# A change to a kernel

A Trainium2 kernel in Tile for eight cores. Each change is traced through the code before it is run; then its result is given, and at the end why.

## The inputs

From the reference program:

~~~python
D_MODEL = 1024
BATCH = 1
SEQ = 256
DEPTH = 2
CTX_LEN = 256
GRID_W = 64
N_EVEN = (DEPTH + 1) // 2
N_ODD = DEPTH // 2
RMS_EPS = 1e-6
ADA_STD = 0.5 * D_MODEL ** -0.5
A_HEADS = 4
A_DK = 128
A_DV = 128
A_CHUNK = 64
A_WIDTH = A_HEADS * A_DV
B_GROUPS = 4
B_CH = 128
B_CHUNK = 128
B_WIDTH = B_GROUPS * B_CH
MIX_WIDTH = A_WIDTH + B_WIDTH
EVEN_IN = 3 * A_HEADS * A_DK + 2 * A_WIDTH + 2 * B_WIDTH
C_HEADS = 8
C_NOPE = 128
C_ROPE = 64
C_V = 128
C_QRANK = 384
C_KVRANK = 256
C_IN = C_QRANK + C_KVRANK + C_ROPE
Q_BLOCK = 128
ROPE_THETA = 10000.0
ATTN_SCALE = (C_NOPE + C_ROPE) ** -0.5
M_GROUPS = 4
M_PER_GROUP = 8
M_EXPERTS = M_GROUPS * M_PER_GROUP
M_TOPK = 2
M_FF = 512
M_ROWS = 256
kernel_name = 'hybrid_hgrn2_gmlp_mla_hmoe_dit'
_drawn_inputs = setup_float32
def setup_float32(seed: int = 0) -> dict:
    key = jax.random.key(0)
    ks = iter(jax.random.split(key, 32))
    nrm = lambda shape, s: jax.random.normal(next(ks), shape, jnp.float32) * s
    gain = lambda shape: 1.0 + nrm(shape, 0.01)
    D = D_MODEL
    return {
        'x': nrm((BATCH, SEQ, D), 1.0),
        'c': nrm((BATCH, D), 1.0),
        'ctx': nrm((BATCH, CTX_LEN, D), 1.0),
        'c_ctx': nrm((D,), 1.0),
        'ada_w': nrm((DEPTH, D, 6 * D), ADA_STD),
        'ada_b': nrm((DEPTH, 6 * D), 0.01),
        'norm_mix_g': gain((DEPTH, D)),
        'norm_ffn_g': gain((DEPTH, D)),
        'ev_w_in': nrm((N_EVEN, D, EVEN_IN), D ** -0.5),
        'ev_lb_logits': nrm((N_EVEN + 1, A_HEADS * A_DK), 0.1),
        'ev_onorm_g': gain((N_EVEN, A_DV)),
        'ev_sgu_g': gain((N_EVEN, B_WIDTH)),
        'ev_w_s': nrm((N_EVEN, B_GROUPS, B_CHUNK, B_CHUNK), B_CHUNK ** -0.5),
        'ev_b_s': 1.0 + nrm((N_EVEN, B_GROUPS, B_CHUNK), 0.01),
        'ev_w_out': nrm((N_EVEN, MIX_WIDTH, D), MIX_WIDTH ** -0.5),
        'od_w_in': nrm((N_ODD, D, C_IN), D ** -0.5),
        'od_q_norm_g': gain((N_ODD, C_QRANK)),
        'od_w_uq': nrm((N_ODD, C_QRANK, C_HEADS * (C_NOPE + C_ROPE)), C_QRANK ** -0.5),
        'od_kv_norm_g': gain((N_ODD, C_KVRANK)),
        'od_w_ukv': nrm((N_ODD, C_KVRANK, C_HEADS * (C_NOPE + C_V)), C_KVRANK ** -0.5),
        'od_w_out': nrm((N_ODD, C_HEADS * C_V, D), (C_HEADS * C_V) ** -0.5),
        'moe_w_r1': nrm((DEPTH, D, M_GROUPS), D ** -0.5),
        'moe_b_r1': nrm((DEPTH, M_GROUPS), 0.01),
        'moe_w_r2': nrm((DEPTH, M_GROUPS, D, M_PER_GROUP), D ** -0.5),
        'moe_b_r2': nrm((DEPTH, M_GROUPS, M_PER_GROUP), 0.01),
        'moe_w_gu': nrm((DEPTH, M_EXPERTS, D, 2 * M_FF), D ** -0.5),
        'moe_w_dn': nrm((DEPTH, M_EXPERTS, M_FF, D), M_FF ** -0.5),
        'final_g': gain((D,)),
    }
def setup_float32(seed=0):
    import zlib
    import numpy as np
    out = dict(_drawn_inputs(seed))
    spreads = {}
    factors = {'ctx': 2.858,
     'ada_b': 3.233,
     'norm_mix_g': 6.736,
     'norm_ffn_g': 5.628,
     'ev_lb_logits': 3.142,
     'ev_onorm_g': 8.0,
     'ev_sgu_g': 8.0,
     'ev_b_s': 8.0,
     'od_q_norm_g': 22.312,
     'od_kv_norm_g': 37.821,
     'moe_b_r1': 7.78,
     'moe_b_r2': 8.0,
     'final_g': 38.539}
    for name, (base, spread) in spreads.items():
        noise = np.random.default_rng([zlib.crc32(name.encode()), seed]).standard_normal(out[name].shape)
        drawn = base * np.exp(spread * noise) if base else spread * noise
        out[name] = __import__('jax').numpy.asarray(drawn.astype(out[name].dtype))
    for name, factor in factors.items():
        out[name] = (out[name] * factor).astype(out[name].dtype)
    return out
def setup_inputs():
    return {k: jnp.asarray(v).astype(jnp.bfloat16) for k, v in setup_float32(0).items()}
~~~

## The kernel

This version passes the check below. Parts that the changes do not touch are left out, as marked.

~~~python
import concourse.tile as tile, concourse.bass as bass
from concourse import mybir
import numpy as np
import ml_dtypes
dt = mybir.dt
A = mybir.AluOpType
F = mybir.ActivationFunctionType
f32, bf = dt.float32, dt.bfloat16
AX = mybir.AxisListType
DBG = None
E8 = ("core_a", "core_b", "hbm")
RG = [list(range(8))]
EPS = 1e-6
def input_shard_spec():
    return {
        "ada_w": (None, None, E8),
        "ada_b": (None, E8),
        "moe_w_gu": (None, E8, None, None),
        "moe_w_dn": (None, E8, None, None),
    }
def _const_tables():
    eye = np.eye(128, dtype=np.float32)
# ... lines 23 to 29 left out
    iota = np.tile(np.arange(1, 65, dtype=np.float32)[None], (128, 1))
# ... lines 31 to 49 left out
    for p in range(8):
# ... lines 51 to 53 left out
        if st == 0:
            core[p, :64, 4:68] = cos[:, 64 * q:64 * q + 64]
            core[p, :64, 68:132] = sin[:, 64 * q:64 * q + 64]
        else:
            core[p, :64, 4:68] = 1
    return big.astype(ml_dtypes.bfloat16), rope, core
def kernel(tc, ins, outs):
    nc = tc.nc
    V, S, G, T, D = nc.vector, nc.scalar, nc.gpsimd, nc.tensor, nc.sync
    def dbg(n, ap):
        if DBG is None:
            return
        d = nc.dram_tensor("dbg_" + n, list(ap.shape), ap.dtype)
        DBG[n] = "dbg_" + n
        D.dma_start(out=d[:], in_=ap)
    pid = nc.partition_id()
    head = pid // 2
    st = pid % 2
    blk = pid // 4
    half = (pid // 2) % 2
    from contextlib import ExitStack
    es = ExitStack()
    with es:
        sb = es.enter_context(tc.tile_pool(name="sb", bufs=1))
        ps = es.enter_context(tc.tile_pool(name="ps", bufs=8, space=bass.MemoryType.PSUM))
        wpool = es.enter_context(tc.tile_pool(name="wp", bufs=4))
        def P(name, shape=(128, 512), dtype=f32):
            return ps.tile(list(shape), dtype, name=name, tag="b")
        def heat(n, w=512):
            hp = P("heat")
            for _ in range(n):
                T.matmul(hp[:, 0:w], identb, bigb[:, 0:w], start=True, stop=True)
        def bcast(dst, src, pattern, **kw):
            with tc.collective(replica_groups=RG, shared_outs=[dst[:]], sems=1) as cc:
                (recv,) = cc.sems
                inc = cc.remote_dma_broadcast_einops(dst[:], src[:], remote_sem=recv, **{kw.get("k", "repeat"): pattern})
                cc.wait_inc(recv, inc, acquire=[dst[:]])
        tb, trope, tcore = _const_tables()
        NB = tb.shape[1]
        bigb = sb.tile([128, NB], bf, name="bigb")
        big = sb.tile([128, NB], f32, name="big")
        corec = sb.tile([128, 132], f32, name="corec")
        vecA = sb.tile([28, 128], bf, name="vecA")
        vecB = sb.tile([50, 128], bf, name="vecB")
        ident = big[:, 0:128]
        mfwd = big[:, 128:256]
        mrev = big[:, 256:384]
        identb = bigb[:, 0:128]
        upperb = bigb[:, 384:512]
        iota = big[:, 512:576]
        m8 = big[:, 576:592].rearrange("p (a b) -> p a b", a=2)
        hmask = big[:, 592:594]
        vt = sb.tile([128, 94], f32, name="vt")
        cm = sb.tile([128, 8, 4], bf, name="cm")
        fx = corec[:, 0:1]
        xT = sb.tile([128, 8, 64], f32, name="xT")
        wro = [sb.tile([128, 8, 36], bf, name=f"wro{l}") for l in range(2)]
        rbias = [sb.tile([64, 36], bf, name=f"rbias{l}") for l in range(2)]
        modall = [sb.tile([128, 48, 2], f32, name=f"modall{l}") for l in range(2)]
        modown = [sb.tile([128, 48], f32, name=f"modown{l}") for l in range(2)]
        e0 = ExitStack()
        s0w = e0.enter_context(tc.tile_pool(name="s0", bufs=1))
        eA = ExitStack()
        sA = eA.enter_context(tc.tile_pool(name="sA", bufs=1))
        xt = sA.tile([128, 2, 1024], bf, name="xt")
        xo = s0w.tile([64, 1024], bf, name="xo")
        adaw = [sA.tile([128, 8, 768], bf, name="adaw0"), None]
        def ld_split(dst, src, nsp, eng=None):
            K = dst.shape[1]
            w = K // nsp
            for i in range(nsp):
                (eng or D).dma_start(out=dst[:, i * w:(i + 1) * w], in_=src[:, i * w:(i + 1) * w])
        def gate(t, ev, n):
            st_ = t.shape[1] // n
            G.tensor_copy(t[0:1, 0:t.shape[1]:st_, 0:1].rearrange("p a b -> p (a b)"), ev[0:1, 0:n])
        D.dma_start(out=vecA[0:8, :], in_=ins["c"][0].rearrange("(k p) -> k p", p=128))
        S.dma_start(out=vecA[8:16, :], in_=ins["c_ctx"][:].rearrange("(k p) -> k p", p=128))
        S.dma_start(out=vecA[16:28, :], in_=ins["ada_b"][:, :].rearrange("l (k p) -> (l k) p", p=128))
        S.dma_start(out=corec[:], in_=nc.inline_tensor(tcore, name="tcore")[bass.ds(pid, 1)].rearrange("a p f -> p (a f)"))
        D.dma_start(out=bigb[:], in_=nc.inline_tensor(tb, name="tb")[:])
        adaw_src = ins["ada_w"][0].rearrange("(k p) n -> p k n", p=128)
        D.dma_start(out=adaw[0][:, 0:4], in_=adaw_src[:, 0:4])
        D.dma_start(out=adaw[0][:, 4:8], in_=adaw_src[:, 4:8])
        with tc.If(st < 1) as cmp:
            D.dma_start(out=xt[:], in_=ins["x"][0].rearrange("(t p) d -> p t d", p=128))
        with cmp.Else():
            D.dma_start(out=xt[:], in_=ins["ctx"][0].rearrange("(t p) d -> p t d", p=128))
        ones = sb.tile([128, 128], f32, name="ones")
        G.memset(ones[:], 1.0)
        warm = sb.tile([1, 2], f32, name="warm")
        S.activation(warm[:], ones[0:1, 0:2], F.Tanh)
        mhalf = sb.tile([128, 4], f32, name="mhalf")
        G.memset(mhalf[:], -0.5)
        S.dma_start(out=vecB[34:50, :], in_=ins["norm_mix_g"][:, :].rearrange("l (k p) -> (l k) p", p=128))
        S.dma_start(out=vecB[24:26, :], in_=ins["ev_lb_logits"][:, bass.ds(head * 128, 128)])
        S.dma_start(out=vecB[31:32, :], in_=ins["ev_onorm_g"][:, :])
        S.dma_start(out=vecB[32:34, :], in_=ins["ev_sgu_g"][0][bass.ds(half * 256, 256)].rearrange("(k p) -> k p", p=128))
        S.dma_start(out=vecB[0:16, :], in_=ins["norm_ffn_g"][:, :].rearrange("l (k p) -> (l k) p", p=128))
        S.dma_start(out=vecB[16:24, :], in_=ins["final_g"][:].rearrange("(k p) -> k p", p=128))
        S.dma_start(out=vecB[26:29, :], in_=ins["od_q_norm_g"][0].rearrange("(k p) -> k p", p=128))
        S.dma_start(out=vecB[29:31, :], in_=ins["od_kv_norm_g"][0].rearrange("(k p) -> k p", p=128))
        hx = sb.tile([64, 2], f32, name="hx")
        G.memset(hx[:, 0:1], 0.5)
        G.tensor_scalar(hx[:, 1:2], corec[0:64, 0:1], 0.5, None, A.mult)
        onesb = sb.tile([128, 128], bf, name="onesb")
        G.memset(onesb[:], 1.0)
        rmask = []
        for i, zc in enumerate((0, 63)):
            rm = s0w.tile([128, 4, 64], f32, name=f"rmask{i}")
            G.memset(rm[:], 1.0)
            G.memset(rm[:, :, zc:zc + 1], 0.0)
            rmask.append(rm[:].rearrange("p a b -> p (a b)"))
        V.tensor_copy(big[:], bigb[:])
        win = ins["ev_w_in"][0]
        def wld(dst, off, n):
            D.dma_start(out=dst, in_=win[:, bass.ds(off, n)].rearrange("(k p) n -> p k n", p=128))
        wf1 = s0w.tile([128, 8, 128], bf, name="wf1")
        wf2 = s0w.tile([128, 8, 128], bf, name="wf2")
        wig = s0w.tile([128, 8, 256], bf, name="wig")
        wq = s0w.tile([128, 8, 128], bf, name="wq")
        wv = s0w.tile([128, 8, 512], bf, name="wv")
        wu = s0w.tile([128, 8, 256], bf, name="wu")
        wld(wf1[:], head * 128 + 512, 128)
        wld(wf2[:], head * 128 + 1024, 128)
        pv = P("pv", (128, 28), bf)
        T.transpose(pv[:], vecA[:], identb[:28, :28])
        V.tensor_copy(vt[:, 0:28], pv[:])
        cs = s0w.tile([128, 16], f32, name="cs")
        S.activation(cs[:], vt[:, 0:16], F.Tanh, scale=0.5)
        V.scalar_tensor_tensor(cs[:], cs[:], 1.0, vt[:, 0:16], A.add, A.mult)
        V.tensor_scalar(cs[:], cs[:], 0.5, None, A.mult)
        csv = cs[:].rearrange("p (s k) -> p k s", s=2)
        V.tensor_copy(cm[:, :, 0:2], csv)
        V.tensor_tensor(cm[:, :, 2:4], csv, cm[:, :, 0:2], A.subtract)
        ss = s0w.tile([128, 2], f32, name="ss")
        junk = sA.tile([128, 1024], bf, name="junk")
        junk2 = sA.tile([128, 1024], bf, name="junk2")
        S.activation(junk[:], xt[:, 0, :], F.Square, accum_out=ss[:, 0:1])
        V.scalar_tensor_tensor(junk2[:], xt[:, 1, :], 1.0, xt[:, 1, :], A.mult, A.mult, accum_out=ss[:, 1:2])
        rs = s0w.tile([128, 2], f32, name="rs")
        V.tensor_scalar(rs[:], ss[:], 1.0 / 1024, EPS, A.mult, A.add)
        G.tensor_tensor(rs[:], rs[:], mhalf[:, 0:2], A.pow)
        dgh = sA.tile([128, 2, 128], bf, name="dgh")
        dgl = sA.tile([128, 2, 128], bf, name="dgl")
        for t in range(2):
            V.tensor_scalar(dgh[:, t, :], ident, rs[:, t:t + 1], None, A.mult)
            V.scalar_tensor_tensor(dgl[:, t, :], ident, rs[:, t:t + 1], dgh[:, t, :], A.mult, A.subtract)
        def adaln(l):
            pa = P(f"pa{l}", (128, 6, 4))
            for p in range(6):
                for k in range(8):
                    T.matmul(pa[:, p, :], adaw[l][:, k, p * 128:(p + 1) * 128], cm[:, k, :], start=(k == 0), stop=(k == 7))
            ml = sb.tile([128, 6, 2], f32, name=f"ml{l}")
            V.tensor_tensor(ml[:], pa[:, :, 0:2], vt[:, 16 + 6 * l:22 + 6 * l].unsqueeze(2).broadcast_to([128, 6, 2]), A.add)
            V.tensor_tensor(ml[:], pa[:, :, 2:4], ml[:], A.add)
            return ml
        def adaln_ex(l, ml):
            ma = modall[l]
            with tc.collective(replica_groups=RG, shared_outs=[ma[:]], sems=1) as cc:
                (recv,) = cc.sems
                inc = cc.remote_dma_broadcast_einops(ma[:].rearrange("p (r k) s -> p r (k s)", r=8), ml[:].rearrange("p k s -> p (k s)"), remote_sem=recv, repeat="R p f -> S p R f")
                cc.wait_inc(recv, inc, acquire=[ma[:]])
            V.tensor_copy(modown[l][:], ma[:, :, bass.ds(st, 1)].rearrange("p a b -> p (a b)"))
        heat(6)
        ml0 = adaln(0)
        adaln_ex(0, ml0)
        def gate2(ap):
            G.tensor_copy(ap, ml0[0:1, 0:ap.shape[-1], 0])
        wsr = s0w.tile([128, 2, 128], bf, name="wsr")
        bsb = s0w.tile([128, 2, 128], bf, name="bsb")
# ... lines 224 to 229 left out
        gate2(xo[0:1, 0:1])
        wld(wig[:, :, 0:128], head * 128 + 1536, 128)
        wld(wig[:, :, 128:256], head * 128 + 2048, 128)
        wld(wq[:], head * 128, 128)
        wld(wv[:, :, 0:256], half * 256 + 3072, 256)
        wld(wv[:, :, 256:512], (half * -256) + 3328, 256)
        wld(wu[:], half * 256 + 2560, 256)
        D.dma_start(out=wsr[:], in_=ins["ev_w_s"][0][bass.ds(half * 2, 2)].rearrange("g t s -> t g s"))
        D.dma_start(out=bsb[:], in_=ins["ev_b_s"][0][bass.ds(half * 2, 2)].rearrange("(o g) t -> o g t", o=1).broadcast_to([128, 2, 128]))
        with tc.If(st < 1) as cmp:
            D.dma_start(out=xo[:], in_=ins["x"][0][bass.ds(head * 64, 64), :])
        with cmp.Else():
            D.dma_start(out=xo[:], in_=ins["ctx"][0][bass.ds(head * 64, 64), :])
        wo = sb.tile([128, 8, 1024], bf, name="wo", tag="wo")
        gate(wo, modown[0], 4)
        ld_split(wo, ins["ev_w_out"][0].rearrange("(k p) n -> p k n", p=128), 4)
        def ld_router(l):
            D.dma_start(out=wro[l][:, :, 0:4], in_=ins["moe_w_r1"][l].rearrange("(k p) n -> p k n", p=128))
            for g in range(4):
                D.dma_start(out=wro[l][:, :, 4 + 8 * g:12 + 8 * g], in_=ins["moe_w_r2"][l][g].rearrange("(k p) n -> p k n", p=128))
            D.dma_start(out=rbias[l][:, 0:4], in_=ins["moe_b_r1"][l:l + 1, :].broadcast_to([64, 4]))
            D.dma_start(out=rbias[l][:, 4:36], in_=ins["moe_b_r2"][l:l + 1].rearrange("o g e -> o (g e)").broadcast_to([64, 32]))
        G.tensor_copy(wro[0][0:1, 0, 0:36:4], modown[0][0:1, 0:9])
        ld_router(0)
        moew = {}
        scrA = wpool.tile([128, 4096], f32, name="scrA", tag="gu")
        scrB = wpool.tile([128, 4, 2, 256], f32, name="scrB", tag="dn")
        def load_exp(l, e, ev=None):
            g_ = wpool.tile([128, 8, 1024], bf, name=f"gu{l}{e}", tag="gu")
            d_ = wpool.tile([128, 4, 1024], bf, name=f"dn{l}{e}", tag="dn")
            if ev is not None:
                gate(g_, ev, 4)
                gate(d_, ev, 2)
            ld_split(g_, ins["moe_w_gu"][l, e].rearrange("(k p) n -> p k n", p=128), 4)
            ld_split(d_, ins["moe_w_dn"][l, e].rearrange("(k p) n -> p k n", p=128), 2)
            moew[l, e] = (g_, d_)
        load_exp(0, 0, modown[0])
        pvB = P("pvB", (128, 50), bf)
        T.transpose(pvB[:], vecB[:], identb[:50, :50])
        V.tensor_copy(vt[:, 44:94], pvB[:])
        gs0 = s0w.tile([128, 8], f32, name="gs0")
        V.scalar_tensor_tensor(gs0[:], modown[0][:, 8:16], 1.0, vt[:, 78:86], A.add, A.mult)
        hTh = s0w.tile([128, 8, 256], bf, name="hTh")
        hTl = s0w.tile([128, 8, 256], bf, name="hTl")
        htmp = [sA.tile([128, 2, 256], f32, name=f"htmp{i}") for i in range(4)]
        for kp in range(4):
            ph = P(f"ph{kp}", (128, 2, 256))
            for kk_ in range(2):
                k = 2 * kp + kk_
                for t in range(2):
                    o_ = ph[:, kk_, t * 128:(t + 1) * 128]
                    T.matmul(o_, xt[:, t, k * 128:(k + 1) * 128], dgh[:, t, :], start=True, stop=False)
                    T.matmul(o_, xt[:, t, k * 128:(k + 1) * 128], dgl[:, t, :], start=False, stop=True)
            ht = htmp[kp]
            for kk_ in range(2):
                k = 2 * kp + kk_
                S.activation(hTh[:, k, :], ph[:, kk_, :], F.Identity, bias=modown[0][:, k:k + 1], scale=gs0[:, k:k + 1])
                if kp == 2:
                    S.activation(ht[:, kk_, :], ph[:, kk_, :], F.Identity, bias=modown[0][:, k:k + 1], scale=gs0[:, k:k + 1])
                    continue
                V.tensor_scalar(ht[:, kk_, :], ph[:, kk_, :], gs0[:, k:k + 1], modown[0][:, k:k + 1], A.mult, A.add)
            (G if kp < 2 else V).tensor_tensor(hTl[:, 2 * kp:2 * kp + 2, :], ht[:], hTh[:, 2 * kp:2 * kp + 2, :], A.subtract)
        hT = (hTh, hTl)
        hb = [s0w.tile([128, 8, 128], bf, name=f"hb{i}") for i in range(2)]
        eA.close()
        eB = ExitStack()
        s0 = eB.enter_context(tc.tile_pool(name="sB", bufs=1, reuse_waits="tile"))
        def acc(out, lhs, rhs, K, hl=2, k0=0):
            n = K * hl
            i = 0
            for z in range(hl):
                for k in range(k0, k0 + K):
                    T.matmul(out, lhs(k, z), rhs(k, z), start=(i == 0), stop=(i == n - 1))
                    i += 1
        pf = P("pf", (128, 2, 256))
        for i, w in enumerate((wf1, wf2)):
            acc(pf[:, i, :], lambda k, z: w[:, k, :], lambda k, z: hT[z][:, k, :], 8)
        th, lf, kk, bb = (scrB[:, i_] for i_ in range(4))
        S.activation(th, pf[:], F.Tanh, scale=0.5)
        lbv = s0.tile([128, 4], f32, name="lbv")
        V.tensor_tensor(lbv[:, 0:1], vt[:, 68:69], vt[:, 69:70], A.subtract)
        S.activation(lbv[:, 1:2], lbv[:, 0:1], F.Tanh, scale=0.5)
        V.tensor_scalar(lbv[:, 2:3], lbv[:, 1:2], -0.25, 0.25, A.mult, A.add)
        V.tensor_scalar(lbv[:, 3:4], lbv[:, 1:2], 0.25, 0.75, A.mult, A.add)
        B1, A1 = lbv[:, 2:3], lbv[:, 3:4]
        nB1 = s0.tile([128, 1], f32, name="nB1")
        V.tensor_scalar(nB1[:], B1, -1.0, None, A.mult)
        onh = s0.tile([128, 1], f32, name="onh")
        V.tensor_scalar(onh[:], vt[:, 75:76], 0.5, None, A.mult)
        vv = s0.tile([128, 2, 128], f32, name="vv")
        sg = s0.tile([128, 2, 128], f32, name="sg")
        tg = s0.tile([128, 2, 128], f32, name="tg")
        pi = P("pi", (128, 2, 256))
        for t in range(2):
            acc(pi[:, t, :], lambda k, z: hT[z][:, k, t * 128:128 + t * 128], lambda k, z: wig[:, k, :], 8)
        S.activation(tg[:], pi[:, :, 128:256], F.Tanh, scale=0.5)
        S.copy(vv[:], pi[:, :, 0:128])
        V.scalar_tensor_tensor(sg[:], tg[:], 1.0, pi[:, :, 128:256], A.add, A.mult)
        pq = P("pq", (128, 256))
        acc(pq[:], lambda k, z: wq[:, k, :], lambda k, z: hT[z][:, k, :], 8)
        V.tensor_copy(hb[0][:], hTh[:, :, bass.ds(blk * 128, 128)])
        V.tensor_copy(hb[1][:], hTl[:, :, bass.ds(blk * 128, 128)])
        pvv = P("pvv")
        acc(pvv[:], lambda k, z: hb[z][:, k, :], lambda k, z: wv[:, k, :], 8)
        pu = P("pu", (128, 2, 128))
        for g in range(2):
            acc(pu[:, g, :], lambda k, z: wu[:, k, g * 128:(g + 1) * 128], lambda k, z: hb[z][:, k, :], 8)
        S.activation(lf, th, F.Ln, bias=A1, scale=B1)
        V.tensor_scalar(kk, th, nB1[:], B1, A.mult, A.add)
        V.tensor_tensor_scan(bb[:, 0, :], rmask[0], lf[:, 0, :], 0.0, A.mult, A.add)
        V.tensor_tensor_scan(bb[:, 1, ::-1], rmask[1][:, ::-1], lf[:, 1, ::-1], 0.0, A.mult, A.add)
        enb = s0.tile([128, 2, 256], f32, name="enb")
        eb = s0.tile([128, 2, 256], f32, name="eb")
        for i in range(2):
            S.activation(enb[:, i, :], bb[:, i, :], F.Exp, scale=-1.0)
            S.activation(eb[:, i, :], bb[:, i, :], F.Exp)
        qT = s0.tile([128, 2, 2, 64], f32, name="qT")
        S.copy(qT[:].rearrange("p t c x -> p (t c x)"), pq[:])
        gv = s0.tile([128, 512], f32, name="gv")
        S.activation(gv[:], pvv[:], F.Gelu_apprx_tanh)
        uT = s0.tile([128, 2, 128], f32, name="uT")
        S.activation(uT[:], pu[:], F.Gelu_apprx_tanh)
        OF = ((0, 64, 63, 0), (64, 0, 0, 1))
        kd, qc, DD, ktT = [], [], [], []
        ptt = P("ptt", (128, 2, 2, 128))
        for i in range(2):
# ... lines 356 to 358 left out
            kd_ = s0.tile([128, 2, 2, 64], f32, name=f"kd{i}")
            V.tensor_tensor(kd_[:].rearrange("p t c x -> p (t c x)"), kk[:, i, :], enb[:, i, :], A.mult)
            d_ = s0.tile([128, 2, 2], f32, name=f"dd{i}")
            V.tensor_copy(d_[:, :, s_:s_ + 1], eb4[:, :, s_, dl:dl + 1])
            V.tensor_tensor(d_[:, :, f_:f_ + 1], eb4[:, :, f_, dl:dl + 1], eb4[:, :, s_, dl:dl + 1], A.mult)
            kl = s0.tile([128, 2, 2, 64], f32, name=f"kl{i}")
# ... lines 365 to 367 left out
            kT_ = s0.tile([128, 2, 128], f32, name=f"ktT{i}")
            S.copy(kT_[:], ptt[:, i])
            ktT.append(kT_)
            kd.append(kd_[:].rearrange("p t c x -> p (t c x)"))
            DD.append([d_[:, t, f_:f_ + 1] for t in range(2)])
        pS = [P(f"pS{i}", (128, 2, 128)) for i in range(2)]
        Sst = s0.tile([128, 2, 128], f32, name="Sst")
        dsc = s0.tile([128, 2, 128], f32, name="dsc")
        for i in range(2):
# ... lines 377 to 380 left out
            V.tensor_tensor(Sst[:, i, :], Sst[:, i, :], pS[i][:, 1 - t1, :], A.add)
            S.copy(dsc[:, i, :], pS[i][:, t1, :])
        snd = s0.tile([128, 4, 2, 2, 64], bf, name="snd")
        hrv = s0.tile([128, 8, 128], bf, name="hrv")
        Srv = scrA[:, 0:2048].rearrange("p (r f) -> p r f", r=8)
        grv = scrA[:, 2048:4096].bitcast(bf).rearrange("p (r f) -> p r f", r=8)
        mixT = s0.tile([128, 8, 2, 64], bf, name="mixT")
        with tc.collective(replica_groups=RG, shared_outs=[Srv, grv, hrv[:]], sems=3) as cc:
# ... lines 389 to 391 left out
            for i in range(2):
                o1, o2, dl, t1 = OF[i]
                cA, cB, cC = (0, 1, 2) if i == 0 else (2, 1, 0)
                f_, s_ = o1 // 64, o2 // 64
                eb4 = eb[:, i, :].rearrange("p (t c x) -> p t c x", t=2, c=2)
                q_ = s0.tile([128, 2, 3, 64], f32, name=f"qc{i}")
# ... lines 398 to 402 left out
            for i in range(2):
                o1, o2, dl, t1 = OF[i]
                cA, cB, cC = (0, 1, 2) if i == 0 else (2, 1, 0)
                msk = mfwd if i == 0 else mrev
                psc = P(f"psc{i}", (128, 2, 192))
                for t in range(2):
                    T.matmul(psc[:, t, :], kd[i][:, t * 128:(t + 1) * 128], qc[i][:, t].rearrange("p c x -> p (c x)"), start=True, stop=True)
                sT = s0.tile([128, 2, 128], f32, name=f"sT{i}")
# ... lines 411 to 420 left out
            bst = s0.tile([128, 6], f32, name="bst")
            bag = s0.tile([128, 2], f32, name="bag")
            V.bn_stats(bst[:], gv[:])
            V.bn_aggr(bag[:], bst[:])
            lrs = s0.tile([128, 1], f32, name="lrs")
            V.tensor_scalar(lrs[:], bag[:, 1:2], EPS, None, A.add)
            G.tensor_tensor(lrs[:], lrs[:], mhalf[:, 0:1], A.pow)
            vn = s0.tile([128, 256], f32, name="vn")
# ... lines 429 to 432 left out
            wsT = s0.tile([128, 2, 128], f32, name="wsT")
# ... lines 434 to 437 left out
            gm = s0.tile([128, 2, 128], f32, name="gm")
# ... lines 439 to 441 left out
            gmz = s0.tile([128, 2, 2, 128], bf, name="gmz")
            S.copy(gmz[:, 0], gm[:])
            V.tensor_tensor(gmz[:, 1], gm[:], gmz[:, 0], A.subtract)
            incG = cc.remote_dma_broadcast_einops(grv, gmz[:].rearrange("p z g t -> p (z g t)"), remote_sem=semG, repeat="R p f -> S p R f")
            cc.wait_inc(semG, incG, acquire=[grv])
            S0 = s0.tile([128, 2, 128], f32, name="S0")
            V.tensor_scalar(S0[:].rearrange("p i v -> p (i v)"), Srv.rearrange("p (h s) f -> p h s f", s=2)[:, bass.ds(head, 1), 1, :].rearrange("p h f -> p (h f)"), fx, None, A.mult)
            S1 = s0.tile([128, 2, 128], f32, name="S1")
            for i in range(2):
                t1 = OF[i][3]
                V.scalar_tensor_tensor(S1[:, i, :], S0[:, i, :], DD[i][t1], dsc[:, i, :], A.mult, A.add)
            for t in range(2):
                for i in range(2):
                    qi = qc[i][:, t, 1:3] if i == 0 else qc[i][:, t, 0:2]
                    T.matmul(po[t][:], qi.rearrange("p c x -> p (c x)"), (S0 if t == OF[i][3] else S1)[:, i, :], start=False, stop=(i == 1))
            oss = s0.tile([128, 2], f32, name="oss")
            og = s0.tile([128, 2, 128], f32, name="og")
# ... lines 459 to 467 left out
            for s_ in range(2):
                S.activation(snd[:, :, s_, 0, :], pot[:], F.Copy, scale=onh[:])
            for s_ in range(2):
                V.scalar_tensor_tensor(snd[:, :, s_, 1, :], pot[:], onh[:], snd[:, :, s_, 0, :], A.mult, A.subtract)
            incH = cc.remote_dma_broadcast_einops(hrv[:], snd[:].rearrange("p q s c t -> p (q s) (c t)"), remote_sem=semH, rearrange="R p S f -> S p R f")
            cc.wait_inc(semH, incH, acquire=[hrv[:]])
        e_x = sb.tile([128, 8, 64], f32, name="tmpx")
        def resid(xv, pyv, l, g, sl=slice(0, 8)):
            n_ = sl.stop - sl.start
            gate_ = modown[l][:, g * 8 + sl.start:g * 8 + sl.stop].unsqueeze(2).broadcast_to([128, n_, 64])
            V.tensor_tensor(e_x[:, sl], pyv, gate_, A.mult)
            V.tensor_tensor(xv[:, sl], xv[:, sl], e_x[:, sl], A.add)
        pxt = P("pxt", (128, 8, 64), bf)
        for k in range(8):
            T.transpose(pxt[:, k, :], xo[:, k * 128:(k + 1) * 128], identb[:64, :64])
        S.copy(xT[:], pxt[:])
        g6 = grv.rearrange("p (a b s) (z g t) -> p a b s z g t", a=2, b=2, z=2, g=2)
        for b in range(2):
            for g in range(2):
                V.tensor_copy(mixT[:, 4 + 2 * b + g], g6[:, bass.ds(blk, 1), b, bass.ds(st, 1), :, g, bass.ds(half * 64, 64)].rearrange("p a s z t -> p (a s z) t"))
        pyg = P("pyg", (128, 8, 64))
        for d in range(8):
            acc(pyg[:, d, :], lambda k, z: wo[:, k, d * 128:(d + 1) * 128], lambda k, z: mixT[:, k, z, :], 4, 2, 4)
        S.copy(mixT[:, 0:4, :, :].rearrange("p h z t -> p h (z t)"), hrv[:].rearrange("p (h s) f -> p h s f", s=2)[:, :, bass.ds(st, 1), :].rearrange("p h s f -> p h (s f)"))
        resid(xT, pyg[:], 0, 2)
        py = P("py", (128, 8, 64))
# ... lines 494 to 500 left out
        el = es.enter_context(tc.tile_pool(name="late", bufs=1, reuse_waits="tile"))
        wuq = el.tile([128, 3, 256], bf, name="wuq")
        wukv = el.tile([128, 2, 256], bf, name="wukv")
        rope = el.tile([64, 512], f32, name="rope")
        sq = sb.tile([128, 8, 64], f32, name="sq")
        hh = sb.tile([128, 8, 64], f32, name="hh")
        hhl = sb.tile([128, 2, 8, 64], bf, name="hhl")
        stv = sb.tile([64, 2], f32, name="stv")
        dgs = sb.tile([64, 2, 64], f32, name="dgs")
# ... lines 510 to 524 left out
        def normmod(l, vcol, si, nm):
            gsx = sb.tile([128, 8], f32, name="gsx" + nm)
            V.scalar_tensor_tensor(gsx[:], modown[l][:, (si + 1) * 8:(si + 2) * 8], 1.0, vt[:, vcol:vcol + 8], A.add, A.mult)
            rp = colstat(xT[:], [(0, 8, 1024)], nm)
            V.tensor_tensor(hh[:], xT[:], gsx[:].unsqueeze(2).broadcast_to([128, 8, 64]), A.mult)
            V.tensor_tensor(hh[:], hh[:], rp[:, 0, :].unsqueeze(1).broadcast_to([128, 8, 64]), A.mult)
            V.tensor_tensor(hh[:], hh[:], modown[l][:, si * 8:(si + 1) * 8].unsqueeze(2).broadcast_to([128, 8, 64]), A.add)
            S.copy(hhl[:, 0], hh[:])
            V.tensor_tensor(hhl[:, 1], hh[:], hhl[:, 0], A.subtract)
        iotab = sb.tile([128, 64], bf, name="iotab")
        V.tensor_copy(iotab[:], iota)
        def moe(l, after_w=None, after_combine=None):
            em = ExitStack()
            m = em.enter_context(tc.tile_pool(name=f"moe{l}", bufs=1, reuse_waits="tile"))
            HL = 2 if l == 0 else 1
            normmod(l, 44 + 8 * l, 3, f"f{l}")
            dbg(f"h2_{l}", hh[:])
            NP = 4
            ydt = f32 if l == 0 else bf
            yb = [m.tile([128, 8, 128], ydt, name=f"yb{i}") for i in range(NP)]
            for i in range(NP):
                G.memset(yb[i][:], 0.0)
            ht = [m.tile([64, 1024], bf, name=f"ht{z}", tag=f"ht{z}") for z in range(HL)]
            hall = [m.tile([128, 4, 1024], bf, name=f"hall{z}", tag=f"hall{z}") for z in range(HL)]
            wall = m.tile([128, 4, 32], f32, name="wall")
            W = m.tile([64, 32], f32, name="W")
            with tc.collective(replica_groups=RG, shared_outs=[h_[:] for h_ in hall] + [wall[:]], sems=HL + 1) as cc:
                def bc16(dst, src, sem):
                    inc = 0
                    for a in range(4):
                        inc += cc.remote_dma_broadcast_einops(dst[:, a, :], src[a * 16:(a + 1) * 16, :], remote_sem=sem, repeat="R p c -> S (R p) c")
                    cc.wait_inc(sem, inc, acquire=[dst[:]])
# ... lines 557 to 559 left out
                for z in range(HL):
# ... lines 561 to 563 left out
                    pts.append(pt)
                    (S.copy if z == 0 else V.tensor_copy)(ht[z][:], pt[:])
                bc16(hall[0], ht[0], cc.sems[0])
                L = m.tile([64, 36], f32, name="L")
                V.tensor_tensor(L[:], pl[:], rbias[l][:], A.add)
                sc = m.tile([64, 8], f32, name="sc")
                V.tensor_reduce(sc[:, 0:1], L[:, 0:4], axis=AX.X, op=A.max)
                gmk = m.tile([64, 4], f32, name="gmk")
                V.tensor_scalar(gmk[:], L[:, 0:4], sc[:, 0:1], -1e30, A.is_lt, A.mult)
                Lm = m.tile([64, 4, 8], f32, name="Lm")
                V.tensor_tensor(Lm[:], L[:, 4:36].rearrange("p (g e) -> p g e", g=4), gmk[:].unsqueeze(2).broadcast_to([64, 4, 8]), A.add)
                Lf = Lm[:].rearrange("p g e -> p (g e)")
                t8 = m.tile([64, 8], f32, name="t8")
                V.max(t8[:], Lf)
                V.tensor_scalar(sc[:, 3:4], t8[:, 0:1], -1.0, None, A.mult)
                ex = m.tile([64, 32], f32, name="ex")
                S.activation(ex[:], Lf, F.Exp, bias=sc[:, 3:4])
                V.tensor_scalar(sc[:, 1:2], sc[:, 0:1], -1.0, None, A.mult)
                e4 = m.tile([64, 4], f32, name="e4")
                S.activation(e4[:], L[:, 0:4], F.Exp, bias=sc[:, 1:2], accum_out=sc[:, 2:3])
                V.scalar_tensor_tensor(W[:], Lf, t8[:, 1:2], ex[:], A.is_ge, A.mult, accum_out=sc[:, 4:5])
                V.tensor_tensor(sc[:, 5:6], sc[:, 4:5], sc[:, 2:3], A.mult)
                V.reciprocal(sc[:, 6:7], sc[:, 5:6])
                V.tensor_scalar(W[:], W[:], sc[:, 6:7], hx[:, l:l + 1], A.mult, A.mult)
                dbg(f"W{l}", W[:])
                bc16(wall, W, cc.sems[HL])
                if HL == 2:
                    bc16(hall[1], ht[1], cc.sems[1])
            if after_w is not None:
                after_w(wall[:, 0, :])
            mk = m.tile([128, 4, 4], bf, name="mk")
            V.tensor_scalar(mk[:], wall[:, :, bass.ds(pid * 4, 4)], 0.0, None, A.is_gt)
            mkf = mk[:].rearrange("p a e -> p (a e)")
            pp = P(f"pp{l}", (128, 20))
# ... lines 598 to 600 left out
            pos = m.tile([128, 4, 4], f32, name="pos")
            V.tensor_tensor(pos[:].rearrange("p a e -> p (a e)"), pp[:, 0:16], mkf, A.mult)
            posb = m.tile([128, 4, 4], bf, name="posb")
            oh = m.tile([128, 4, 4, 64], bf, name="oh")
            def onehot():
                V.tensor_copy(posb[:], pos[:])
                for a in range(4):
                    V.tensor_tensor(oh[:, a], posb[:, a].unsqueeze(2).broadcast_to([128, 4, 64]), iotab[:].unsqueeze(1).broadcast_to([128, 4, 64]), A.is_equal)
            onehot()
            wl = m.tile([128, 4, 4], f32, name="wl")
            V.tensor_copy(wl[:], wall[:, :, bass.ds(pid * 4, 4)])
            whl = m.tile([128, 4, 8], bf, name="whl")
            V.tensor_copy(whl[:, :, 0:4], wl[:])
# ... lines 614 to 617 left out
            cmx = m.tile([1, 1], f32, name="cmx")
            V.tensor_reduce(cmx[:], pcn[0:1, :], axis=AX.X, op=A.max)
            cmi = m.tile([1, 1], dt.int32, name="cmi")
            V.tensor_copy(cmi[:], cmx[:])
            xg = m.tile([128, HL, 8, 256], bf, name="xg")
            at = [m.tile([128, HL, 4, 64], bf, name=f"at{e}") for e in range(4)]
            tgs = [m.tile([128, 4, 64], f32, name=f"tgm{i}", tag=f"tgm{i}") for i in range(2)]
            def experts(ohT, at, nm):
                pw = P(f"pw{nm}", (128, 2, 8))
                ws = m.tile([128, 2], f32, name="ws" + nm)
                wst = m.tile([128, 2, 8], f32, name="wst" + nm)
                for z in range(HL):
                    for dp in range(4):
                        pg = P(f"pg{nm}{z}{dp}", (128, 2, 256))
                        for d2 in range(2):
                            d = 2 * dp + d2
                            for a in range(4):
                                T.matmul(pg[:, d2, :], hall[z][:, a, d * 128:(d + 1) * 128], oh[:, a].rearrange("p e j -> p (e j)"), start=(a == 0), stop=(a == 3))
                        (S.copy if dp % 2 == 0 else V.tensor_copy)(xg[:, z, 2 * dp:2 * dp + 2, :], pg[:])
                for pr in range(2):
                    pt = P(f"poh{nm}{pr}", (128, 4, 128), bf)
# ... lines 639 to 645 left out
                for e in range(4):
# ... lines 647 to 650 left out
                    tg = tgs[e % 2]
                    S.activation(tg[:], pgu[:, 0:4, :], F.Tanh, scale=0.5)
                    V.scalar_tensor_tensor(tg[:], tg[:], 1.0, pgu[:, 0:4, :], A.add, A.mult)
                    if HL == 2:
                        V.tensor_tensor(tg[:], tg[:], pgu[:, 4:8, :], A.mult)
                        S.copy(at[e][:, 0], tg[:])
                        V.tensor_tensor(at[e][:, 1], tg[:], at[e][:, 0], A.subtract)
                    else:
                        V.tensor_tensor(at[e][:, 0], tg[:], pgu[:, 4:8, :], A.mult)
                return ws
            def down(eo, ws, at, nm):
                for nh in range(2):
                    for pr in range(2):
                        pd = P(f"pd{nm}{pr}{nh}")
                        for ee in (2 * pr, 2 * pr + 1):
                            o_ = (ee % 2) * 64
                            acc(pd[o_:o_ + 64, :], lambda k, z: at[ee][:, z, k, :], lambda k, z: moew[l, ee][1][:, k, nh * 512:(nh + 1) * 512], 4, HL)
                        S.activation(eo[:, pr, 0, nh * 512:(nh + 1) * 512], pd[:], F.Copy, scale=ws[:, pr:pr + 1])
                        if HL == 2:
                            V.scalar_tensor_tensor(eo[:, pr, 1, nh * 512:(nh + 1) * 512], pd[:], ws[:, pr:pr + 1], eo[:, pr, 0, nh * 512:(nh + 1) * 512], A.mult, A.subtract)
            def combine(ohT, eo, d, nm):
                nr = 8 if l == 0 else 4
                pc = P(f"pc{nm}{d}", (128, nr, 64))
                i = 0
                for pr in range(2):
                    for z in range(HL):
                        T.matmul(pc[:].rearrange("p r t -> p (r t)"), eo[:, pr, z, d * 128:(d + 1) * 128], ohT[:, pr, 0:8:8 // nr].rearrange("p r a c -> p r (a c)"), start=(i == 0), stop=(i == 2 * HL - 1))
                        i += 1
                yv = yb[d // 2][:, 0:8:8 // nr, (d % 2) * 64:(d % 2) * 64 + 64]
                V.tensor_tensor(yv, pc[:], yv, A.add)
            ohT = m.tile([128, 2, 8, 4, 16], bf, name="ohT")
            eo = m.tile([128, 2, HL, 1024], bf, name="eo")
            wsm = experts(ohT, at, f"m{l}")
            ohT2 = m.tile([128, 2, 8, 4, 16], bf, name="ohT2", tag="ht0")
            eo2 = m.tile([128, 2, HL, 1024], bf, name="eo2")
            atx = m.tile([128, 2, HL, 4, 64], bf, name="atx", **({"tag": "ht1"} if HL == 2 else {}))
# ... lines 687 to 698 left out
            yr = [m.tile([128, 2, 8, 128], ydt, name=f"yr{i}", **({"tag": f"hall{i}"} if HL == 2 else {})) for i in range(2)]
# ... lines 700 to 720 left out
        def aw0(ev):
            load_exp(0, 2, ev)
            load_exp(0, 3, ev)
            adaw[1] = sb.tile([128, 8, 768], bf, name="adaw1", tag="wo")
            gate(adaw[1], ev, 4)
            ld_split(adaw[1], ins["ada_w"][1].rearrange("(k p) n -> p k n", p=128), 4)
        def ac0():
            adaln_ex(1, adaln(1))
        moe(0, aw0, ac0)
        e1 = ExitStack()
        s1 = e1.enter_context(tc.tile_pool(name="s1", bufs=1, reuse_waits="tile"))
        wi = sb.tile([128, 8, 768], bf, name="wi", tag="wo")
# ... lines 733 to 735 left out
        gate(wuq, xT[:, 7, :], 1)
        D.dma_start(out=wuq[:, :, 0:192], in_=ins["od_w_uq"][0][:, bass.ds(pid * 192, 192)].rearrange("(k p) n -> p k n", p=128))
        gate(wukv, xT[:, 7, :], 1)
        D.dma_start(out=wukv[:], in_=ins["od_w_ukv"][0][:, bass.ds(pid * 256, 256)].rearrange("(k p) n -> p k n", p=128))
        D.dma_start(out=rope[:], in_=nc.inline_tensor(trope, name="trope")[:])
        ld_router(1)
        load_exp(1, 0, xT[:, 7, :])
        wo1 = s1.tile([128, 8, 1024], bf, name="wo1")
# ... lines 744 to 759 left out
        pj = s1.tile([128, 6, 64], f32, name="pj")
# ... lines 761 to 763 left out
        kr2 = s1.tile([64, 64], f32, name="kr2")
        V.tensor_tensor(pj[0:64, 5, :], pkr[:, 0, :], corec[0:64, 4:68], A.mult)
        V.tensor_tensor(kr2[:], pkr[:, 1, :], corec[0:64, 68:132], A.mult)
        V.tensor_tensor(pj[0:64, 5, :], pj[0:64, 5, :], kr2[:], A.add)
        for c in range(5):
            V.scalar_tensor_tensor(pj[:, c, :], pj[:, c, :], vt[:, 70 + c:71 + c], rq[:, 0 if c < 3 else 1, :], A.mult, A.mult)
        pjk = s1.tile([128, 2, 3, 64], bf, name="pjk")
        pjq = s1.tile([128, 2, 3, 64], bf, name="pjq")
        pak = s1.tile([128, 8, 384], bf, name="pak")
        paq = s1.tile([128, 8, 384], bf, name="paq")
        with tc.collective(replica_groups=RG, shared_outs=[pak[:], paq[:]], sems=2) as cc:
            for i_, (src_, buf_, dst_) in enumerate(((pj[:, 3:6], pjk, pak), (pj[:, 0:3], pjq, paq))):
                S.copy(buf_[:, 0], src_)
                V.tensor_tensor(buf_[:, 1], src_, buf_[:, 0], A.subtract)
                inc = cc.remote_dma_broadcast_einops(dst_[:], buf_[:].rearrange("p z c t -> p (z c t)"), remote_sem=cc.sems[i_], repeat="R p f -> S p R f")
# ... lines 779 to 789 left out
        qn = s1.tile([128, 256], f32, name="qn")
        S.copy(qn[:], pqn[:].rearrange("p a b -> p (a b)"))
        kn = s1.tile([128, 512], f32, name="kn")
        S.copy(kn[:], pkn[:].rearrange("p a b -> p (a b)"))
        qr = s1.tile([64, 2, 256], f32, name="qr")
        V.tensor_tensor(qr[:], pqr[:].rearrange("p c a b -> p c (a b)"), rope[:].rearrange("p (c t) -> p c t", c=2), A.mult)
        V.tensor_tensor(qr[:, 0], qr[:, 0], qr[:, 1], A.add)
        krf = s1.tile([64, 8, 64], f32, name="krf")
        V.tensor_tensor(krf[:], pv4[0:64, :, 0, 2, :], pv4[0:64, :, 1, 2, :], A.add)
        kvh = s1.tile([128, 2, 8, 64], bf, name="kvh")
        V.tensor_copy(kvh[:].rearrange("p c r t -> p r c t"), pv4[:, :, 0, 0:2, :])
        vb = s1.tile([128, 4, 128], bf, name="vb")
        pvb = P("pvb", (128, 4, 128))
        for t in range(4):
            acc(pvb[:, t, :], lambda k, z: kvh[:, k, 2 * t:2 * t + 2, :].rearrange("p r t -> p (r t)"), lambda k, z: wukv[:, k, 128:256], 2, 1)
        S.copy(vb[:], pvb[:])
        osn = s1.tile([128, 4, 2, 64], bf, name="osn")
        SCL = float(192 ** -0.5)
        mx = s1.tile([128, 6], f32, name="mx")
        poT = P("poT", (128, 256))
        for t in range(2):
# ... lines 811 to 815 left out
            pb = s1.tile([128, 512], bf, name=f"pb{t}")
            S.activation(pb[:], psc[:], F.Exp, bias=mx[:, t:t + 1], scale=SCL, accum_out=mx[:, 2 + t:3 + t])
            V.reciprocal(mx[:, 4 + t:5 + t], mx[:, 2 + t:3 + t])
            V.tensor_scalar(pb[:], pb[:], mx[:, 4 + t:5 + t], None, A.mult)
# ... lines 820 to 822 left out
            pbT = s1.tile([128, 4, 128], bf, name=f"pbT{t}")
# ... lines 824 to 826 left out
        for s_ in range(2):
            (S.copy if s_ == 0 else V.tensor_copy)(osn[:, :, s_, :], poT[:].rearrange("p (q t) -> p q t", q=4))
        orv = s1.tile([128, 8, 64], bf, name="orv")
        with tc.collective(replica_groups=RG, shared_outs=[orv[:]], sems=1) as cc:
# ... lines 831 to 844 left out
        fin = es.enter_context(tc.tile_pool(name="fin", bufs=1, reuse_waits="tile"))
        fo = fin.tile([64, 2, 512], bf, name="fo")
        fa = [fin.tile([64, 8, 512], bf, name=f"fa{i}") for i in range(2)]
        with tc.collective(replica_groups=RG, shared_outs=[f_[:] for f_ in fa], sems=2) as cc:
            for hf in range(2):
                pfo = P(f"pfo{hf}", (64, 512))
                for k in range(4):
                    T.transpose(pfo[:, k * 128:(k + 1) * 128], hh[:, hf * 4 + k, :], ident)
                (S.copy if hf == 0 else V.tensor_copy)(fo[:, hf], pfo[:])
                inc = cc.remote_dma_broadcast_einops(fa[hf][:], fo[:, hf], remote_sem=cc.sems[hf], repeat="R p f -> S p R f")
                cc.wait_inc(cc.sems[hf], inc, acquire=[fa[hf][:]])
# ... lines 856 to 858 left out
~~~

## The check

Each version is built for the chip and then run in the instruction-level simulator with its race detector on. The run must end, and the outputs must be finite and agree with the reference within bounds. A version can fail by a data race, a semaphore race, a deadlock, NaN or inf, wrong values, a read of memory that it has not written, or a refusal by the build. The simulator fills memory that was never written with NaN and refuses most reads of bytes that still belong to an earlier tile. Tile gives a tile its slot at its first write; tiles of one tag take their slots in the order in which the code first writes them, while other ready work may be reordered; a deadlock over slots is found when the kernel is built.

## Change 1, to the kernel above

~~~diff
--- before.py
+++ after.py
@@ -129,7 +129,6 @@
         D.dma_start(out=vecA[0:8, :], in_=ins["c"][0].rearrange("(k p) -> k p", p=128))
         S.dma_start(out=vecA[8:16, :], in_=ins["c_ctx"][:].rearrange("(k p) -> k p", p=128))
         S.dma_start(out=vecA[16:28, :], in_=ins["ada_b"][:, :].rearrange("l (k p) -> (l k) p", p=128))
-        S.dma_start(out=corec[:], in_=nc.inline_tensor(tcore, name="tcore")[bass.ds(pid, 1)].rearrange("a p f -> p (a f)"))
         D.dma_start(out=bigb[:], in_=nc.inline_tensor(tb, name="tb")[:])
         adaw_src = ins["ada_w"][0].rearrange("(k p) n -> p k n", p=128)
         D.dma_start(out=adaw[0][:, 0:4], in_=adaw_src[:, 0:4])
@@ -144,14 +143,6 @@
         S.activation(warm[:], ones[0:1, 0:2], F.Tanh)
         mhalf = sb.tile([128, 4], f32, name="mhalf")
         G.memset(mhalf[:], -0.5)
-        S.dma_start(out=vecB[34:50, :], in_=ins["norm_mix_g"][:, :].rearrange("l (k p) -> (l k) p", p=128))
-        S.dma_start(out=vecB[24:26, :], in_=ins["ev_lb_logits"][:, bass.ds(head * 128, 128)])
-        S.dma_start(out=vecB[31:32, :], in_=ins["ev_onorm_g"][:, :])
-        S.dma_start(out=vecB[32:34, :], in_=ins["ev_sgu_g"][0][bass.ds(half * 256, 256)].rearrange("(k p) -> k p", p=128))
-        S.dma_start(out=vecB[0:16, :], in_=ins["norm_ffn_g"][:, :].rearrange("l (k p) -> (l k) p", p=128))
-        S.dma_start(out=vecB[16:24, :], in_=ins["final_g"][:].rearrange("(k p) -> k p", p=128))
-        S.dma_start(out=vecB[26:29, :], in_=ins["od_q_norm_g"][0].rearrange("(k p) -> k p", p=128))
-        S.dma_start(out=vecB[29:31, :], in_=ins["od_kv_norm_g"][0].rearrange("(k p) -> k p", p=128))
         hx = sb.tile([64, 2], f32, name="hx")
         G.memset(hx[:, 0:1], 0.5)
         G.tensor_scalar(hx[:, 1:2], corec[0:64, 0:1], 0.5, None, A.mult)
@@ -173,6 +164,7 @@
         wq = s0w.tile([128, 8, 128], bf, name="wq")
         wv = s0w.tile([128, 8, 512], bf, name="wv")
         wu = s0w.tile([128, 8, 256], bf, name="wu")
+        D.dma_start(out=corec[:], in_=nc.inline_tensor(tcore, name="tcore")[bass.ds(pid, 1)].rearrange("a p f -> p (a f)"))
         wld(wf1[:], head * 128 + 512, 128)
         wld(wf2[:], head * 128 + 1024, 128)
         pv = P("pv", (128, 28), bf)
@@ -180,6 +172,14 @@
         V.tensor_copy(vt[:, 0:28], pv[:])
         cs = s0w.tile([128, 16], f32, name="cs")
         S.activation(cs[:], vt[:, 0:16], F.Tanh, scale=0.5)
+        S.dma_start(out=vecB[34:50, :], in_=ins["norm_mix_g"][:, :].rearrange("l (k p) -> (l k) p", p=128))
+        S.dma_start(out=vecB[24:26, :], in_=ins["ev_lb_logits"][:, bass.ds(head * 128, 128)])
+        S.dma_start(out=vecB[31:32, :], in_=ins["ev_onorm_g"][:, :])
+        S.dma_start(out=vecB[32:34, :], in_=ins["ev_sgu_g"][0][bass.ds(half * 256, 256)].rearrange("(k p) -> k p", p=128))
+        S.dma_start(out=vecB[0:16, :], in_=ins["norm_ffn_g"][:, :].rearrange("l (k p) -> (l k) p", p=128))
+        S.dma_start(out=vecB[16:24, :], in_=ins["final_g"][:].rearrange("(k p) -> k p", p=128))
+        S.dma_start(out=vecB[26:29, :], in_=ins["od_q_norm_g"][0].rearrange("(k p) -> k p", p=128))
+        S.dma_start(out=vecB[29:31, :], in_=ins["od_kv_norm_g"][0].rearrange("(k p) -> k p", p=128))
         V.scalar_tensor_tensor(cs[:], cs[:], 1.0, vt[:, 0:16], A.add, A.mult)
         V.tensor_scalar(cs[:], cs[:], 0.5, None, A.mult)
         csv = cs[:].rearrange("p (s k) -> p k s", s=2)
@@ -283,11 +283,11 @@
             ht = htmp[kp]
             for kk_ in range(2):
                 k = 2 * kp + kk_
-                S.activation(hTh[:, k, :], ph[:, kk_, :], F.Identity, bias=modown[0][:, k:k + 1], scale=gs0[:, k:k + 1])
                 if kp == 2:
                     S.activation(ht[:, kk_, :], ph[:, kk_, :], F.Identity, bias=modown[0][:, k:k + 1], scale=gs0[:, k:k + 1])
-                    continue
-                V.tensor_scalar(ht[:, kk_, :], ph[:, kk_, :], gs0[:, k:k + 1], modown[0][:, k:k + 1], A.mult, A.add)
+                else:
+                    V.tensor_scalar(ht[:, kk_, :], ph[:, kk_, :], gs0[:, k:k + 1], modown[0][:, k:k + 1], A.mult, A.add)
+            S.copy(hTh[:, 2 * kp:2 * kp + 2, :], ht[:])
             (G if kp < 2 else V).tensor_tensor(hTl[:, 2 * kp:2 * kp + 2, :], ht[:], hTh[:, 2 * kp:2 * kp + 2, :], A.subtract)
         hT = (hTh, hTl)
         hb = [s0w.tile([128, 8, 128], bf, name=f"hb{i}") for i in range(2)]
~~~

### Trace

1. Hunks in order.
 - Hunk 1 deletes the `S.dma_start` that filled `corec` ([128, 132] f32, pool `sb`, one slot).
 - Hunk 2 deletes eight ACT-queue loads into `vecB` ([50, 128] bf16).
 - Hunk 3 adds the `corec` load on `D`, after the `wu` tile call and before `wld(wf1[:]...)`.
 - Hunk 4 adds the eight `vecB` loads after `S.activation(cs[:], vt[:, 0:16], F.Tanh, scale=0.5)`.
 - Hunk 5, in the `kp` loop, replaces the per-column Identity into `hTh` with one `S.copy(hTh[:, 2 * kp:2 * kp + 2, :], ht[:])`, and turns the `continue` into an `else`.
 - No semaphore, pool tag or PSUM bank is added.

2. `corec`: which lines touch it, and in what order? `fx = corec[:, 0:1]` only makes a view. Reads in printed code, in order:
 - `G.tensor_scalar(hx[:, 1:2], corec[0:64, 0:1], 0.5, None, A.mult)`, in the block of `hx`;
 - `fx` as the scalar of the `S0` instruction, in the even layer;
 - `corec[0:64, 4:68]` and `corec[0:64, 68:132]` for `pj` and `kr2`.
 The only printed writer is the moved load.

3. Does the moved load still come before the `hx` read? Textually the `hx` line is followed by `onesb`, the two `rmask` trips, `V.tensor_copy(big[:], bigb[:])`, `win`, `wld`, six weight tiles, and only then the new `D.dma_start(out=corec[:], ...)`. Hunk 2 shows the `hx` line as unchanged context, so it was not moved with the load. At the time the Pool instruction is recorded, the 64 x 1 column of `corec` has no earlier write.

4. Could the scheduler put the load first? Dependencies are recorded from access history in the order of the code. A read followed by a write of the same bytes is a write-after-read, so the load is held until the read is done. Being on a different queue does not help; the edge itself fixes the wrong order on every schedule. The tile also receives its slot only at its first write, which is that later load, so the read precedes even the slot. Either way it names bytes that nothing has written.

5. Does the value matter? `hx[:, 1:2]` is consumed in `moe` through `V.tensor_scalar(W[:], W[:], sc[:, 6:7], hx[:, l:l + 1], A.mult, A.mult)` with l=1. With NaN fill, 0.5 * NaN is NaN, so all of layer 1's `W` would become NaN. That is a consequence much later than the read in step 2. The readers of `fx` and of the rope columns come after the load and get correct data.

6. `vecB`: is it read before its new place? Its printed reader is `T.transpose(pvB[:], vecB[:], identb[:50, :50])`, after `load_exp(0, 0, modown[0])`, well below hunk 4. Rows loaded are 34-50, 24-26, 31-32, 32-34, 0-16, 16-24, 26-29 and 29-31; together they cover 0 to 49 with no gap. `head` and `half` are defined at the top. The first transpose reads `vecA`, whose three loads stay in place. This move is sound.

7. `hTh`: who writes what it now copies? For kp=0, both trips of `kk_` write `ht[:, 0, :]` and `ht[:, 1, :]` by `V.tensor_scalar`, from one PSUM input with [128, 1] pointer scalars. For kp=2, ACT writes both halves. For kp=3, the DVE writes them again. Then `S.copy` reads the full [128, 2, 256] f32 of SBUF and writes `hTh[:, 6:8, :]` in bf16, the same shape, a legal ScalarE operation. Across the four trips columns 0 to 7 of `hTh` are all filled.

8. Does the high/low pair still sum up? `hTl` is `ht - hTh`, and `hTh` is now the bf16 rounding of that same `ht`, so the residual is exact to the second rounding. `htmp` holds four separate tiles, so no trip overwrites another. `S.copy` follows the `ht` writers and precedes the subtract by tracked dependencies. Each `ph` bank also loses an ACT reader for kp other than 2, which removes traffic. No fault arises here.

9. The contents of `_const_tables` are partly left out, but column 0 of `core` matters only once loaded. Forecast: the moved `vecB` loads and the rewritten `hTh` are harmless, while the `hx` instruction reads `corec` before its only write, on every schedule. The unwritten read is met first; NaN in layer 1 would be its later sign, and a builder that objects to a read without a slot would be objecting to the same thing.

Verdict before the run: it reads memory that it has not written, or goes out of bounds (chance of passing: 3 in 100).

### Result

The version read memory that it had not written, or went out of bounds.

~~~text
concourse.bass_interp.WorkerFailure: Worker process crashed during simulation: 1 (exit code 1), 2 (exit code 1), 3 (exit code 1), 4 (exit code 1), 5 (exit code 1), 6 (exit code 1), 7 (exit code 1), 8 (exit code 1)
Worker 1 raised RuntimeError: Attempt to read data for sbuf tensor corec_112 (id: 8) accessed memory that's uninitialized
(The other workers' errors are in this exception's `raised`, and on stderr.)
~~~

## Trying a fix

Steps 3 and 4 found it: `corec_112` in the message is `corec`, whose column 0 the `hx[:, 1:2]` instruction reads before the moved load, on all eight workers. The repair puts that read behind the load and leaves the load late on `D`.

~~~diff
--- before.py
+++ after.py
@@ -146,5 +146,4 @@
         hx = sb.tile([64, 2], f32, name="hx")
         G.memset(hx[:, 0:1], 0.5)
-        G.tensor_scalar(hx[:, 1:2], corec[0:64, 0:1], 0.5, None, A.mult)
         onesb = sb.tile([128, 128], bf, name="onesb")
         G.memset(onesb[:], 1.0)
@@ -166,4 +165,5 @@
         wu = s0w.tile([128, 8, 256], bf, name="wu")
         D.dma_start(out=corec[:], in_=nc.inline_tensor(tcore, name="tcore")[bass.ds(pid, 1)].rearrange("a p f -> p (a f)"))
+        G.tensor_scalar(hx[:, 1:2], corec[0:64, 0:1], 0.5, None, A.mult)
         wld(wf1[:], head * 128 + 512, 128)
         wld(wf2[:], head * 128 + 1024, 128)
~~~

The `hx` read is now recorded after the only write of `corec`, so it waits for the load; `fx` and the rope columns are read later still, and `hx` itself only in `moe`. No tile or tag is added. The remaining risk is a fault the early stop hid, in the moved `vecB` loads or in the `hTh` copy, and both look complete in rows and columns. That risk is small. Chance of passing: 93 in 100.

The patched version passed the check.

The run confirms the cause: with the `hx` read recorded behind the load, the check passes, and the moved `vecB` loads and the `hTh` copy pass with it (the patched version was not run on a chip). The patch cures the fault and keeps the late load. What it gives up is the early place of the `hx` product, whose Pool instruction now waits for the later load. Moving the load back above the `hx` line would also serve, at the cost of that part of the change.

## Why change 1 failed

Tile derives dependencies from the order in which the code accesses a tile: a read recorded with no earlier write waits for nothing, and a write recorded later is ordered after that read. Before the change the ACT-queue load stood above every printed reader, so the `hx` instruction was a read-after-write that waited for its DMA.

A chip would be harmed: the read would return whatever SBUF held, and layer 1's routing weights would be scaled by leftover data (not run).

The trace in hindsight. Right, and by the true cause: steps 2 to 4 list the readers, find the single printed writer below the early read, and rule out a reordering that could save it.

The soundness of the `vecB` move and of the new `hTh` copy, argued in steps 6 to 8, is supported by the patched version, which keeps both and passed. Step 9 leaves `_const_tables` aside without resting on it.

To carry over. When a load is moved later in a Tile kernel, list every reader of its tile in code order, small setup instructions on other engines included, and check that none that needs the loaded bytes now stands above the load.
